# Two-layer mLSTM, SSD and retention network with convolutional feed-forward

A Trainium2 kernel in raw Bass, and a series of changes to it. Each change is traced through the code, then its result is given.

Weight tiles reach the PE in chunks through a ring of four, and each fp32 product is formed from high and low `F32R` parts that accumulate in one of four `gemm` PSUM banks. The sequence-mixing matmuls are a numbered list, `JOBS`: the PE takes job n into `mixb[n % 4]` after job n - 4 has been emptied, raises `mix_done`, and ACT or DVE empties the bank and raises `mix_act` or `mix_dve`. Pool fills constant areas, builds masked operands, and streams the `c_in` and `r_in` states through three `st` slots with one load and one store semaphore per slot. SBUF areas overlap and are reused by phase, so explicit semaphore counts order every write, read, load and store across the engines.

## The inputs

The reference program's inputs, by name, type and shape:

~~~text
x_prompt: float32 [1, 256, 1024]
x_sample: float32 [8, 4, 1024]
state_mlstm_C: float32 [1, 8, 4, 128, 256]
state_mlstm_n: float32 [1, 8, 4, 128]
state_mlstm_m: float32 [1, 8, 4]
state_ssd_conv: float32 [1, 8, 3, 1536]
state_ssd_h: float32 [1, 8, 16, 64, 128]
state_ret_S: float32 [1, 8, 8, 128, 256]
state_ffn_conv: float32 [2, 8, 2, 5632]
norm_mix_g: float32 [2, 1024]
norm_ffn_g: float32 [2, 1024]
norm_final_g: float32 [1024]
even_w_in: float32 [1, 1024, 5656]
mlstm_igate_b: float32 [1, 4]
mlstm_fgate_b: float32 [1, 4]
mlstm_norm_g: float32 [1, 1024]
ssd_conv_w: float32 [1, 4, 1536]
ssd_conv_b: float32 [1, 1536]
ssd_dt_bias: float32 [1, 16]
ssd_A_log: float32 [1, 16]
ssd_D: float32 [1, 16]
ssd_norm_g: float32 [1, 1024]
even_w_out: float32 [1, 2048, 1024]
odd_w_in: float32 [1, 1024, 6144]
ret_norm_g: float32 [1, 2048]
odd_w_out: float32 [1, 2048, 1024]
ffn_w_up: float32 [2, 1024, 5632]
ffn_conv_w: float32 [2, 3, 5632]
ffn_conv_b: float32 [2, 5632]
ffn_w_down: float32 [2, 2816, 1024]
~~~

## The kernel

This version passes the check below. Parts that the changes do not touch are left out, as marked.

~~~python
import math
from contextlib import ExitStack
import numpy as np
import concourse.bass as bass
from concourse import mybir
F32 = mybir.dt.float32
F32R = mybir.dt.float32r
ALU = mybir.AluOpType
ACT = mybir.ActivationFunctionType
P = 128
D = 1024
KD = D // P
TP, NB, TS = 256, 8, 4
NS = NB * TS
T = TP + NS
EPS = 1e-6
AH, AV = 4, 256
CH, CV = 8, 256
BH, BP, BG = 16, 64, 2
HG = BH // BG
GW = HG * BP
KSCALE = P ** -0.5
FF = 2816
KF = FF // P
XB = 12
W1, W2 = 3, 2
CHUNK = 8
RING = 4
BLK = 2 * P + P + NS
LOG_GAMMA = [math.log1p(-2.0 ** (-5.0 - h)) for h in range(CH)]
EVEN = [("q", i) for i in range(AH)] + [("k", i) for i in range(AH)] + [("v", i) for i in range(8)] \
    + [("gates", 0)] + [("og", i) for i in range(8)] + [("z", i) for i in range(8)] \
    + [("xbc", i) for i in range(XB)]
ODD = [("rq", i) for i in range(CH)] + [("rk", i) for i in range(CH)] + [("rv", i) for i in range(16)] \
    + [("rg", i) for i in range(16)]
UP = [("up", i) for i in range(2 * KF)]
OUT = [("out", i) for i in range(KD)]
PHASES = [("even", EVEN, KD), ("even_out", OUT, 16), ("up0", UP, KD), ("down0", OUT, KF),
# ... lines 39 to 48 left out
TILES, START, CHUNKS = plan_tiles()
BY_DVE = ("gates", "out", "rq", "rk")
def last_chunk(t):
    return (TILES[t][4] + TILES[t][3] - 1) // CHUNK
def emptied_by(t):
    return "dve" if TILES[t][1] in BY_DVE else "act"
EMPTIED = []
for _t in range(len(TILES)):
    EMPTIED.append(1 + sum(emptied_by(u) == emptied_by(_t) for u in range(_t)))
JOBS = []
def _jobs():
    def job(name, by):
        JOBS.append((name, by))
    def heads(kind, n):
# ... lines 63 to 77 left out
    for i in range(8):
        job(f"v{i}", "dve")
    for name in ("col0", "col1", "adec", "sdec"):
        job(name, "dve")
    heads("a", AH)
    for i in range(8):
        job(f"xn{i}", "dve")
    for g in range(BG):
        job(f"bn{g}", "act")
    for g in range(BG):
        job(f"cb{g}", "dve")
    for h in range(BH):
        job(f"sbc{h}", "dve")
        if h:
            job(f"say{h - 1}", "act")
    job(f"say{BH - 1}", "act")
    for g in range(BG):
        job(f"si{g}", "dve")
        job(f"sp{g}", "act")
        for b in range(NB):
            job(f"su{g}.{b}", "dve")
    for i in range(8):
        job(f"sy{i}", "dve")
    for g in range(BG):
        job(f"sn{g}", "act")
    job("norm1", "act")
    job("norm2", "act")
    for i in range(16):
        job(f"rv{i}", "dve")
    heads("r", CH)
    job("norm3", "act")
    job("norm4", "act")
_jobs()
JOB = {name: n for n, (name, _) in enumerate(JOBS)}
JOB_EMPTIED = [1 + sum(by == JOBS[n][1] for _, by in JOBS[:n]) for n in range(len(JOBS))]
CONSTS = {}
# ... lines 114 to 118 left out
CONST_W = _at
VECS = {}
# ... lines 121 to 126 left out
VEC_W = _at
CHUNK_READ = []
# ... lines 129 to 137 left out
def build(nc, xin, wts, consts, starts, vecs, sconv, fconv, c_in, r_in, h_in,
          y_out, c_out, cp_out, m_out, sconv_out, h_out, hp_out, r_out, rp_out, f_out):
    ctx = ExitStack()
    with ctx:
        words = nc.sbuf_bytes_remaining // 4 - 32
        at0 = nc.sbuf_base
        ctx.enter_context(nc.sbuf_tensor("arena", [P, words], F32))
        top = at0 + 4 * words
        class Area:
            def __init__(self, at):
                self.at = (at + 31) // 32 * 32
            def take(self, name, shape, dt=F32):
                t = nc.alloc_sbuf_tensor_at(name, shape, dt, offset=self.at)
                self.at += (int(np.prod(shape[1:])) * 4 + 31) // 32 * 32
                assert self.at <= top, name
                return t
# ... lines 154 to 174 left out
        HH = ffn.take("HH", [P, KF, T], F32R)
        HL = ffn.take("HL", [P, KF, T], F32R)
        att = Area(conv.at)
        E = att.take("E", [P, 2, BLK])
# ... lines 179 to 197 left out
        YH = y2.take("YH", [P, 8, T], F32R)
        YL = y2.take("YL", [P, 8, T], F32R)
# ... lines 200 to 206 left out
        ac = even.take("ac", [P, T])
        rsm = even.take("rsm", [P, 6, 16])
        rw = Area(conv.at)
        slab = rw.take("slab", [P, 2, T])
        rows = rw.take("rows", [P, 9, T])
        dg = rw.take("dg", [P, NB, BH])
        resets = rw.take("resets", [P, 2, T])
        assert rw.at <= at_pout
        sd = Area(keep.at)
        rst2 = sd.take("rst2", [P, BG, T])
        xdt = sd.take("xdt", [P, 3, D])
        yn = sd.take("yn", [P, 3, D])
        bnat = sd.take("bnat", [P, 3, BG, P])
        bm = sd.take("bm", [P, NB, BG, P])
        cm = sd.take("cm", [P, BG, NB, NS])
        cbm = sd.take("cbm", [P, BG, BLK])
        E2 = sd.take("E2", [P, 2, BLK])
        ty = sd.take("ty", [P, 2, T])
        itmp = sd.take("itmp", [P, GW])
        pst = sd.take("pst", [P, 2, GW])
        sts = sd.take("sts", [P, NB, GW])
        assert sd.at <= ml.at
        odd = Area(att.at)
        rqT = odd.take("rqT", [P, CH, T])
        rkT = odd.take("rkT", [P, CH, T])
        rvA = odd.take("rvA", [P, 3, CH, CV])
        gT = odd.take("gT", [P, 8, T])
        y3 = Area(att.at)
        RH = y3.take("RH", [P, 8, T], F32R)
        RL = y3.take("RL", [P, 8, T], F32R)
        def const(name):
            at, w = CONSTS[name]
            return cst[:, at:at + w]
        def v(name, i=0, p=P):
            return vec[0:p, VECS[name][0] + i:VECS[name][0] + i + 1]
        ident, ones, mask, dist = (const(n) for n in ("ident", "ones", "mask", "dist"))
        own = const("own").rearrange("p (b l) -> p b l", b=NB)
        mine = const("mine")
        m0 = vec[0:AH, VECS["m0"][0]:VECS["m0"][0] + NB]
        bank = [ctx.enter_context(nc.psum_tensor(f"gemm{i}", [P, 512], F32)) for i in range(4)]
        mixb = [ctx.enter_context(nc.psum_tensor(f"mix{i}", [P, 512], F32)) for i in range(4)]
        def mb(name):
            return mixb[JOB[name] % 4]
        def sem(name):
            return ctx.enter_context(nc.semaphore(name))
        resets_in, scratch_free = sem("resets_in"), sem("scratch_free")
        x_in, const_in, vec_in, sst_in, fst_in = (sem(n) for n in ("x_in", "const_in", "vec_in", "sst_in", "fst_in"))
        raw_in = [sem(f"raw_in{i}") for i in range(RING)]
        st_in = [sem(f"st_in{i}") for i in range(3)]
        st_out = [sem(f"st_out{i}") for i in range(3)]
        sts_in = [sem(f"sts_in{i}") for i in range(NB)]
        sts_out = [sem(f"sts_out{i}") for i in range(NB)]
        pout_out = [sem(f"pout_out{i}") for i in range(2)]
        pst_out, fout_out, small_out, y_stored = (sem(n) for n in ("pst_out", "fout_out", "small_out", "y_stored"))
        act_step, dve_step, pool_step = sem("act_step"), sem("dve_step"), sem("pool_step")
        hi_ready, lo_ready, mid_read = sem("hi_ready"), sem("lo_ready"), sem("mid_read")
        gemm_done, mix_done = sem("gemm_done"), sem("mix_done")
        gemm_act, gemm_dve = sem("gemm_act"), sem("gemm_dve")
        mix_act, mix_dve = sem("mix_act"), sem("mix_dve")
        x_ready, sq_ready, rstd_ready = sem("x_ready"), sem("sq_ready"), sem("rstd_ready")
        h_ready, xhi_ready, xlo_ready = sem("h_ready"), sem("xhi_ready"), sem("xlo_ready")
# ... lines 268 to 277 left out
        class Steps:
            def __init__(self, eng, own_sem):
                self.eng, self.own, self.count, self.last = eng, own_sem, {}, None
            def do(self, ins, s=None):
                s = self.own if s is None else s
                self.count[s.name] = self.count.get(s.name, 0) + 1
                ins.then_inc(s, 1)
                self.last = (s, self.count[s.name])
            def settle(self):
                self.eng.wait_ge(*self.last)
        def wait_tile(eng, t):
            eng.wait_ge(gemm_done, t + 1)
        def wait_tile_empty(eng, t):
            eng.wait_ge(gemm_act if emptied_by(t) == "act" else gemm_dve, EMPTIED[t])
        def wait_job(eng, name):
            eng.wait_ge(mix_done, JOB[name] + 1)
        def wait_empty(eng, name):
            n = JOB[name]
            eng.wait_ge(mix_act if JOBS[n][1] == "act" else mix_dve, JOB_EMPTIED[n])
        def wait_read(eng, c):
            kind, n = CHUNK_READ[c]
            eng.wait_ge(gemm_done if kind == "tile" else mid_read, n)
        def smp(ap):
            return ap[:, TP:T].rearrange("p (b t) -> p b t", b=NB)
        def padded(ap, w, at=0):
            s = at + w + TP
            return ap[:, s:s + NB * (w + TS)].rearrange("p (b t) -> p b t", b=NB)
        def bc(ap, axis, n):
            a = ap.unsqueeze(axis)
            return a.broadcast_to([*a.shape[:axis], n, *a.shape[axis + 1:]])
        YA = ((hH, hL), (YH, YL))
        YR = ((hH, hL), (RH, RL))
        T0 = START["even"]
        XBC0 = T0 + 33
        HEADS = [("a", h, h) for h in range(AH)] + [("r", h, AH + h) for h in range(CH)]
        def state_dram(n, out):
            hg, x = divmod(n, 2)
            kind, h, _ = HEADS[hg]
            t = (c_out if out else c_in) if kind == "a" else (r_out if out else r_in)
            w = AV + 1 if kind == "a" else CV
            return t[h][:, 4 * x:4 * x + 4, :], w
        block = ctx.enter_context(nc.Block())
        @block.sync
        def _(sp):
            sp.dma_start(xT[:], xin).then_inc(x_in, 16)
            sp.dma_start(vec[:], vecs).then_inc(vec_in, 16)
            sp.dma_start(cst[:], consts).then_inc(const_in, 16)
            sp.dma_start(resets[0:BH], starts).then_inc(resets_in, 16)
            for c in range(CHUNKS):
                if c >= RING:
# ... lines 328 to 333 left out
        def _(pe):
# ... lines 335 to 346 left out
                    xh, xl = rhs(k)
                    h = wh[:, c % RING, pos * P:(pos + 1) * P]
                    lo = wl[:, c % RING, pos * P:(pos + 1) * P]
                    mm(out, h, xh, start=(k == 0), stop=False)
                    mm(out, h, xl, start=False, stop=False)
                    last = mm(out, lo, xh, start=False, stop=(k == K - 1))
                    if pos == CHUNK - 1 and k < K - 1:
                        last.then_inc(mid_read, 1)
                last.then_inc(gemm_done, 1)
            turn_of = [0]
            def free_bank(name):
                n = JOB[name]
                assert n == turn_of[0], name
                turn_of[0] += 1
                if n >= 4:
                    wait_empty(pe, JOBS[n - 4][0])
                return mb(name)
            def norm(n):
                out = free_bank(f"norm{n}")[:, 0:T]
                for i in range(KD):
                    pe.wait_ge(sq_ready, KD * n + i + 1)
                    last = mm(out, ones, hF[:, i, :], start=(i == 0), stop=(i == KD - 1))
                last.then_inc(mix_done, 1)
            def normed(k):
                return hH[:, k, :], hL[:, k, :]
            def turn(name, src):
                out = free_bank(name)
# ... lines 374 to 381 left out
            def scores(out, k, q):
                mm(out[:, 0:TP], k[:, 0:P], q[:, 0:TP], start=True, stop=True)
                mm(out[:, TP:TP + P], k[:, P:TP], q[:, P:TP], start=True, stop=True)
                return mm(out[0:NS, TP + P:BLK], k[:, TP:T], q[:, TP:T], start=True, stop=True)
            def head(kind, h, hg, q, k, va, w):
                if kind == "a":
                    out = free_bank(f"abc{h}")
                    mm(out[:, 0:T], ident[0:AH, h:h + 1].broadcast_to([AH, P]), nM[0:AH, :],
                       start=True, stop=True).then_inc(mix_done, 1)
                else:
                    pe.wait_ge(rope_ready, CH + h + 1)
                out = free_bank(f"{kind}sc{h}")
                scores(out, k, q).then_inc(mix_done, 1)
                turn(f"{kind}kn{h}", k)
                s = Sp[:, hg % 2, :]
                wait_empty(pe, f"{kind}sc{h}")
                out = free_bank(f"{kind}o0{h}")
                mm(out[:, 0:w], s[:, 0:P], va(0), start=True, stop=True).then_inc(mix_done, 1)
                out = free_bank(f"{kind}o1{h}")
                mm(out[:, 0:w], s[:, P:TP], va(0), start=True, stop=False)
                mm(out[:, 0:w], s[:, TP:TP + P], va(1), start=False, stop=True).then_inc(mix_done, 1)
                out = free_bank(f"{kind}oi{h}")
                pe.wait_ge(qm_ready, hg + 1)
                for b in range(NB):
                    n = 2 * hg + b // 4
                    pe.wait_ge(st_in[n % 3], 16 * (n // 3 + 1))
                    last = mm(out[0:NS, 0:w], qTm[:, hg % 2, b, :], st[:, n % 3, b % 4, 0:w],
                              start=(b == 0), stop=(b == NB - 1))
                last.then_inc(mix_done, 1)
                out = free_bank(f"{kind}os{h}")
                mm(out[0:NS, 0:w], s[0:NS, TP + P:BLK], va(2)[0:NS], start=True, stop=True).then_inc(mix_done, 1)
                out = free_bank(f"{kind}sp{h}")
                wait_empty(pe, f"{kind}kn{h}")
                mm(out[:, 0:w], kg[:, hg % 2, 0, :], va(0), start=True, stop=False)
                mm(out[:, 0:w], kg[:, hg % 2, 1, :], va(1), start=False, stop=True).then_inc(mix_done, 1)
                for b in range(NB):
                    out = free_bank(f"{kind}ss{h}.{b}")
                    mm(out[:, 0:w], kgm[0:NS, b, :], va(2)[0:NS], start=True, stop=True).then_inc(mix_done, 1)
                pe.wait_ge(yn_ready, hg + 1)
                for i in range(2):
                    turn_back(f"{kind}yt{2 * h + i}", lambda g: num[:, hg % 2, g, i * P:(i + 1) * P])
            def ffn(l):
                norm(2 * l + 1)
                for i in range(2 * KF):
                    tile(START[f"up{l}"] + i, normed, (xlo_ready, KD * (2 * l + 1)) if i == 0 else None)
                for i in range(KD):
                    tile(START[f"down{l}"] + i, lambda k: (HH[:, k, :], HL[:, k, :]),
                         (hidlo_ready, KF * l) if i == 0 else None)
# ... lines 430 to 447 left out
            for h in range(AH):
                head("a", h, h, qT[:, h, :], kT[:, h, :], lambda g: vA[:, g, h, :], AV + 1)
            pe.wait_ge(silu_done, XB)
            for i in range(8):
                turn(f"xn{i}", xbcT[:, i, :])
            for g in range(BG):
                turn(f"bn{g}", xbcT[:, 8 + g, :])
            for g in range(BG):
                out = free_bank(f"cb{g}")
                scores(out, xbcT[:, 8 + g, :], xbcT[:, 10 + g, :]).then_inc(mix_done, 1)
            def say(h):
                out = free_bank(f"say{h}")
                pe.wait_ge(e_ready, h + 1)
# ... lines 461 to 474 left out
            for g in range(BG):
                sl = slice(g * GW, (g + 1) * GW)
                out = free_bank(f"si{g}")
                pe.wait_ge(bm_ready, BG)
                for b in range(NB):
                    pe.wait_ge(sts_in[b], 16 * (g + 1))
# ... lines 481 to 486 left out
                for b in range(NB):
                    out = free_bank(f"su{g}.{b}")
                    mm(out[:, :], bm[0:NS, b, g, :], xdt[0:NS, 2, sl], start=True, stop=True).then_inc(mix_done, 1)
            pe.wait_ge(ynat_ready, BG)
            for i in range(8):
                turn_back(f"sy{i}", lambda g: yn[:, g, i * P:(i + 1) * P])
# ... lines 493 to 519 left out
        def _(eng):
# ... lines 521 to 536 left out
            def norm(n):
                if n == 0:
                    eng.wait_ge(x_in, 16)
                    eng.wait_ge(vec_in, 16)
                else:
                    eng.wait_ge(xlo_ready, KD * n)
                if n in (1, 3):
                    eng.wait_ge(ylo_ready, 16 if n == 1 else 32)
                for i in range(KD):
                    if n:
                        eng.wait_ge(x_ready, KD * (n - 1) + i + 1)
                    s.do(act(hF[:, i, :], xT[:, i, :], ACT.Square), sq_ready)
                wait_job(eng, f"norm{n}")
                s.do(act(rstd[:], mb(f"norm{n}")[:, 0:T], ACT.Ln, scale=1.0 / D, bias=eps), mix_act)
                s.settle()
                s.do(act(rstd[:], rstd[:], ACT.Exp, scale=-0.5), rstd_ready)
                if n == 4:
                    return
                for i in range(KD):
                    eng.wait_ge(h_ready, KD * n + i + 1)
                    s.do(act(hH[:, i, :], hF[:, i, :], ACT.Copy), xhi_ready)
            def y_high(n, dst, src):
                s.do(act(dst, src, ACT.Copy), yhi_ready)
            def head(kind, h, hg, Y, w):
                wait = f"{kind}sc{HEADS[hg - 2][1]}"
                if kind == "a":
                    wait_empty(eng, f"abc{h}")
                    s.do(act(E[:, hg % 2, 0:TP + P], E[:, hg % 2, 0:TP + P], ACT.Exp))
                    s.do(act(E[0:NS, hg % 2, TP + P:BLK], E[0:NS, hg % 2, TP + P:BLK], ACT.Exp), exp_ready)
                else:
                    if h == 0:
                        eng.wait_ge(rope_ready, 2 * CH)
                    if h >= 2:
                        wait_empty(eng, f"rsc{h - 2}")
                    s.do(act(E[:, hg % 2, :], dist, ACT.Exp, scale=LOG_GAMMA[h]), exp_ready)
                if h == 0:
                    eng.wait_ge(zeroed, 3 if kind == "a" else 5)
                if hg >= 2:
                    kk, hh, _ = HEADS[hg - 2]
                    wait_job(eng, f"{kk}yt{2 * hh + 1}")
                for g in range(2):
                    wait_job(eng, f"{kind}o{g}{h}")
                    s.do(act(num[:, hg % 2, g, 0:w], mb(f"{kind}o{g}{h}")[:, 0:w], ACT.Copy), mix_act)
                if hg >= 2:
                    eng.wait_ge(pout_out[hg % 2], 16 * (hg // 2))
                wait_job(eng, f"{kind}sp{h}")
                s.do(act(pout[:, hg % 2, 0:w], mb(f"{kind}sp{h}")[:, 0:w], ACT.Copy), mix_act)
                eng.wait_ge(var_ready, hg + 1)
                s.do(act(sm[:, 5, :], sm[:, 4, :], ACT.Ln, bias=eps))
                s.settle()
                s.do(act(sm[:, 6, :], sm[:, 5, :], ACT.Exp, scale=-0.5), inv_ready)
                for i in range(2):
                    n = 2 * h + i
                    wait_empty(eng, f"{kind}yt{n}")
                    y_high(n, Y[n // 8][0][:, n % 8, :], yF[:, n % 2, :])
            def ffn(l):
                norm(2 * l + 1)
                t0 = START[f"up{l}"]
                eng.wait_ge(zeroed, 4 + 2 * l)
                def silu(j):
                    eng.wait_ge(conv_done, XB + 2 * KF * l + 2 * j + 1)
                    if j >= 2:
                        eng.wait_ge(hid_ready, KF * l + j - 1)
                    s.do(act(sgate[:, j % 2, 0:304], cy[:, 2 * (j % 2), 0:304], ACT.Silu), silu_done)
                def high(j):
                    eng.wait_ge(hid_ready, KF * l + j + 1)
                    s.do(act(HH[:, j, :], hidF[:, j % 3, :], ACT.Copy), hidhi_ready)
                for j in range(KF + 2):
                    if j < KF:
                        for x in range(2):
                            i = 2 * j + x
                            split(last_chunk(t0 + i) + 3)
                            wait_tile(eng, t0 + i)
                            n = XB + 2 * KF * l + i
                            if n >= 4:
                                eng.wait_ge(conv_done, n - 3)
                                eng.wait_ge(tail_done, n - 3)
                            b = bank[(t0 + i) % 4]
                            p = pad[:, n % 4, 1:]
                            s.do(act(p[:, W2:W2 + TP], b[:, 0:TP], ACT.Copy))
                            s.do(act(padded(p, W2)[:, :, W2:], smp(b), ACT.Copy), gemm_act)
                    if 1 <= j <= KF:
                        silu(j - 1)
                    if j >= 2:
                        high(j - 2)
                for i in range(KD):
                    split(last_chunk(START[f"down{l}"] + i) + 3)
            def silu_x(i):
                eng.wait_ge(conv_done, i + 1)
                s.do(act(xbcT[:, i, 0:TP], cy[:, i % 4, 0:TP], ACT.Silu))
                s.do(act(smp(xbcT[:, i, :]), padded(cy[:, i % 4, :], W1, -W1)[:, :, W1:], ACT.Silu), silu_done)
            split(2)
            norm(0)
            eng.wait_ge(zeroed, 1)
            for t in range(T0, START["even_out"]):
                kind, i = TILES[t][1:3]
# ... lines 633 to 664 left out
                elif kind == "xbc":
                    if i >= 4:
                        eng.wait_ge(conv_done, i - 3)
                        eng.wait_ge(tail_done, i - 3)
                    p = pad[:, i % 4, :]
                    s.do(act(p[:, W1:W1 + TP], b[:, 0:TP], ACT.Copy))
                    s.do(act(padded(p, W1)[:, :, W1:], smp(b), ACT.Copy), gemm_act)
                    if i >= 1:
                        silu_x(i - 1)
            silu_x(XB - 1)
            for h in range(AH):
                head("a", h, h, YA, AV + 1)
            eng.wait_ge(scratch_free, 1)
            for g in range(BG):
                wait_job(eng, f"bn{g}")
                b = mb(f"bn{g}")
                s.do(act(bnat[:, 0:2, g, :], b[:, 0:TP].rearrange("p (g n) -> p g n", g=2), ACT.Copy))
                s.do(act(bnat[0:NS, 2, g, :], b[0:NS, TP:TP + P], ACT.Copy), mix_act)
            for h in range(BH + 1):
                if h < BH:
                    wait_empty(eng, f"sbc{h}")
                    s.do(act(E2[:, h % 2, 0:TP + P], E2[:, h % 2, 0:TP + P], ACT.Exp))
                    s.do(act(E2[0:NS, h % 2, TP + P:BLK], E2[0:NS, h % 2, TP + P:BLK], ACT.Exp), exp2_ready)
                if h:
                    wait_job(eng, f"say{h - 1}")
                    b = mb(f"say{h - 1}")
                    sl = slice((h - 1) * BP, h * BP)
                    s.do(act(yn[:, 0:2, sl], b[:, 0:2 * BP].rearrange("p (g n) -> p g n", g=2), ACT.Copy))
# ... lines 693 to 704 left out
            for b in range(NB):
                eng.wait_ge(sts_out[b], 16 * BG)
            for i in range(8):
                eng.wait_ge(yg_ready, i + 1)
# ... lines 709 to 735 left out
        def _(eng):
# ... lines 737 to 749 left out
            def norm(n):
                if n == 0:
                    eng.wait_ge(vec_in, 16)
                eng.wait_ge(rstd_ready, n + 1)
                for i in range(KD):
                    do(stt(out=hF[:, i, :], in0=xT[:, i, :], scalar=v(f"norm{n}", i), in1=rstd[:],
                           op0=ALU.mult, op1=ALU.mult), h_ready if n < 4 else y_ready)
                if n == 4:
                    return
                for i in range(KD):
                    eng.wait_ge(xhi_ready, KD * n + i + 1)
                    do(tt(hL[:, i, :], hF[:, i, :], hH[:, i, :].bitcast(F32), ALU.subtract), xlo_ready)
# ... lines 762 to 774 left out
            def column(s_, i, g):
                n = NS if g == 2 else P
                return cols[0:n, g, P * s_ + i:P * s_ + i + 1]
            def head(kind, h, hg, q, k, Y, w):
# ... lines 779 to 848 left out
                for i in range(2):
                    n = 2 * h + i
                    wait_job(eng, f"{kind}yt{n}")
                    if n >= 2:
                        eng.wait_ge(ylo_ready, (16 if kind == "r" else 0) + n - 1)
                    if kind == "a":
                        gate, gain = hF[:, n, :], v("ag", n)
# ... lines 856 to 872 left out
            def ffn(l):
                norm(2 * l + 1)
                t0 = START[f"up{l}"]
                for j in range(KF + 2):
                    if j < KF:
                        for x in range(2):
                            i = 2 * j + x
                            n = XB + 2 * KF * l + i
                            split(last_chunk(t0 + i) + 3)
                            wait_tile_empty(eng, t0 + i)
                            if x == 0 and j >= 2:
                                eng.wait_ge(silu_done, XB + KF * l + j - 1)
                            convolve(n, pad[:, n % 4, 1:], 304,
                                     [v("fcw", (2 * KF * l + i) * 3 + d) for d in range(3)],
                                     v("fcb", 2 * KF * l + i))
                    if 1 <= j <= KF:
                        p, sl = j - 1, (j - 1) % 2
                        eng.wait_ge(silu_done, XB + KF * l + p + 1)
                        eng.wait_ge(conv_done, XB + 2 * KF * l + 2 * p + 2)
                        if p >= 3:
                            eng.wait_ge(hidlo_ready, KF * l + p - 2)
                        g, u, o = sgate[:, sl, :], cy[:, 2 * sl + 1, :], hidF[:, p % 3, :]
                        do(tt(o[:, 0:TP], g[:, 0:TP], u[:, 0:TP], ALU.mult))
                        do(tt(smp(o), padded(g, W2, -W2)[:, :, W2:], padded(u, W2, -W2)[:, :, W2:],
                              ALU.mult), hid_ready)
                    if j >= 2:
                        p = j - 2
                        eng.wait_ge(hidhi_ready, KF * l + p + 1)
                        do(tt(HL[:, p, :], hidF[:, p % 3, :], HH[:, p, :].bitcast(F32), ALU.subtract), hidlo_ready)
                out_tiles(f"down{l}", 2 * l + 1)
            def gate_rows(t):
# ... lines 904 to 922 left out
                kp, dp = resets[:, 0, :], resets[:, 1, :]
                eng.wait_ge(resets_in, 16)
                scan = nc.vector.tensor_tensor_scan
                cum = rows[a4, 8, :]
# ... lines 927 to 938 left out
                M = rows[a4, 1, :]
# ... lines 940 to 960 left out
            for t in range(T0, START["even_out"]):
                kind, i = TILES[t][1:3]
                split(last_chunk(t) + 3)
                if kind == "gates":
                    eng.wait_ge(zeroed, 2)
                    gate_rows(t)
                if 10 <= t <= 17:
                    n = t - 10
                    if n == 0:
                        eng.wait_ge(zeroed, 2)
                    turned(f"v{n}", lambda g, p: vA[0:p, g, n // 2, (n % 2) * P:(n % 2) * P + P])
                if kind == "xbc" and i >= 1 or t == START["even_out"] - 1:
                    for m in ([i - 1] if t < START["even_out"] - 1 else [i - 1, i]):
                        wait_tile_empty(eng, XBC0 + m)
                        if m >= 4:
                            eng.wait_ge(silu_done, m - 3)
                        convolve(m, pad[:, m % 4, :], 312, [v("scw", m * 4 + d) for d in range(4)], v("scb", m))
            for c in range(2):
                turned(f"col{c}", lambda g, p: cols[0:p, g, c * P:(c + 1) * P])
            wait_job(eng, "adec")
            do(copy(adec[:], mb("adec")[:, 0:AH * NB].rearrange("p (h b) -> p h b", h=AH)), mix_dve)
            wait_job(eng, "sdec")
            do(copy(sdec[:], mb("sdec")[:, 0:NB * BH].rearrange("p (b h) -> p b h", b=NB)), mix_dve)
            settle()
            for h in range(AH):
                head("a", h, h, qT[:, h, :], kT[:, h, :], YA, AV + 1)
            eng.wait_ge(scratch_free, 1)
            for i in range(8):
                wait_job(eng, f"xn{i}")
                b = mb(f"xn{i}")
                dtc = cols[:, :, P + 32 + 2 * i:P + 32 + 2 * i + 2]
                for g in range(3):
                    n = NS if g == 2 else P
                    do(tt(xdt[0:n, g, i * P:(i + 1) * P].rearrange("p (h e) -> p h e", h=2),
                          b[0:n, g * P:(g + 1) * P].rearrange("p (h e) -> p h e", h=2),
                          bc(dtc[0:n, g, :], 2, BP), ALU.mult), mix_dve if g == 2 else None)
            for g in range(BG):
                wait_job(eng, f"cb{g}")
                b = mb(f"cb{g}")
# ... lines 1000 to 1002 left out
            for h in range(BH + 1):
                if h < BH:
                    wait_job(eng, f"sbc{h}")
                    if h >= 2:
                        wait_job(eng, f"say{h - 2}")
                    b, x = mb(f"sbc{h}"), E2[:, h % 2, :]
                    do(ts(x[:, 0:TP], b[:, 0:TP], column(1, h, 0), 0.0, ALU.subtract, ALU.min))
                    do(ts(x[:, TP:TP + P], b[:, P:TP], column(1, h, 1), 0.0, ALU.subtract, ALU.min))
                    do(ts(x[0:NS, TP + P:BLK], b[0:NS, TP:T], column(1, h, 2), 0.0, ALU.subtract, ALU.min), mix_dve)
                if h:
# ... lines 1013 to 1016 left out
                    do(tt(x[0:NS, TP + P:BLK], x[0:NS, TP + P:BLK], c[0:NS, TP + P:BLK], ALU.mult), e_ready)
            wait_job(eng, f"say{BH - 1}")
            for g in range(3):
                n = NS if g == 2 else P
                x = xdt[0:n, g, :].rearrange("p (h e) -> p h e", h=BH)
                do(tt(x, x, bc(cols[0:n, g, P + 96:P + 96 + BH], 2, BP), ALU.mult), xw_ready if g == 2 else None)
            for g in range(BG):
# ... lines 1024 to 1027 left out
                settle()
                wait_empty(eng, f"say{BH - 1}")
                y = yn[0:NS, 2, g * GW:(g + 1) * GW]
                do(tt(y, y, itmp[0:NS, :], ALU.add), ynat_ready)
# ... lines 1032 to 1073 left out
        def _(eng):
            s = Steps(eng, pool_step)
            do, settle = s.do, s.settle
            tt, copy = nc.gpsimd.tensor_tensor, nc.gpsimd.tensor_copy
            eng.dma_start(sst[:], sconv).then_inc(sst_in, 16)
            eng.dma_start(fst[:], fconv).then_inc(fst_in, 16)
            do(nc.gpsimd.memset(pad[:], 0.0), zeroed)
            do(nc.gpsimd.memset(slab[:], 0.0))
            do(nc.gpsimd.memset(cols[:], 1.0))
            do(nc.gpsimd.memset(vA[:, :, :, AV:AV + 1], 1.0), zeroed)
            settle()
            def load(n):
                if n >= 3:
                    eng.wait_ge(st_out[n % 3], 16 * (n // 3))
                src, w = state_dram(n, False)
                eng.dma_start(st[:, n % 3, :, 0:w], src).then_inc(st_in[n % 3], 16)
            def zero_attention():
                do(nc.gpsimd.memset(num[:], 0.0))
                do(nc.gpsimd.memset(mv[:], 0.0), zeroed)
            def fill(n, x, kept, w):
                if n >= 4:
                    eng.wait_ge(conv_done, n - 3)
                do(copy(padded(x, w)[:, :, 0:w], kept), fill_done)
            def keep_rows(n, x, dst, w, t):
                wait_tile_empty(eng, t)
                do(copy(dst[:, 0:w], x[:, TP:TP + w]))
                do(copy(dst[:, w:(NB + 1) * w].rearrange("p (b r) -> p b r", b=NB), padded(x, w)[:, :, TS:TS + w]), tail_done)
            def head(kind, h, hg, q, w):
                sl = hg % 2
                if hg >= 2:
                    kk, hh, _ = HEADS[hg - 2]
                    wait_job(eng, f"{kk}oi{hh}")
                if kind == "r":
                    eng.wait_ge(rope_ready, h + 1)
                    if h == 0:
                        pass
                do(tt(qTm[:, sl], bc(q[:, TP:T], 1, NB), own, ALU.mult), qm_ready)
                if kind == "a":
                    eng.wait_ge(exp_ready, hg + 1)
                    do(tt(E[:, sl, 0:TP + P], E[:, sl, 0:TP + P], mask[:, 0:TP + P], ALU.mult))
                    do(tt(E[0:NS, sl, TP + P:BLK], E[0:NS, sl, TP + P:BLK], mask[0:NS, TP + P:BLK], ALU.mult), w_ready)
                wait_empty(eng, f"{kind}sp{h}")
                eng.dma_start(cp_out[h] if kind == "a" else rp_out[h], pout[:, sl, 0:w]).then_inc(pout_out[sl], 16)
                last = AH if kind == "a" else AH + CH
                for x in range(2):
                    n = 2 * hg + x
                    wait_empty(eng, f"{kind}ss{h}.{4 * x + 3}")
                    dst, _ = state_dram(n, True)
                    eng.dma_start(dst, st[:, n % 3, :, 0:w]).then_inc(st_out[n % 3], 16)
                    if n + 3 < 2 * last:
                        load(n + 3)
            def ffn(l):
                for i in range(2 * KF + 3):
                    n = XB + 2 * KF * l + i
                    if i < 2 * KF:
                        if l == 1 and i == 0:
                            eng.wait_ge(fout_out, 16)
                        fill(n, pad[:, n % 4, 1:], fst[:, l, i, :, :], W2)
                    if i >= 3:
                        m = i - 3
                        keep_rows(n - 3, pad[:, (n - 3) % 4, 1:], fout[:, m, :], W2, START[f"up{l}"] + m)
                eng.wait_ge(tail_done, XB + 2 * KF * (l + 1))
                eng.dma_start(f_out[l], fout[:]).then_inc(fout_out, 16)
            eng.wait_ge(sst_in, 16)
            eng.wait_ge(fst_in, 16)
            eng.wait_ge(const_in, 16)
            for i in range(XB + 3):
                if i < XB:
                    if i >= 4:
                        pass
                    fill(i, pad[:, i % 4, :], sst[:, i], W1)
                if i >= 3:
                    keep_rows(i - 3, pad[:, (i - 3) % 4, :], sout[:, i - 3, :], W1, XBC0 + i - 3)
            eng.wait_ge(slab_ready, 1)
            eng.dma_start(m_out, rsm[0:AH, 1, 0:NB + 1]).then_inc(small_out, 16)
            eng.wait_ge(tail_done, XB)
            eng.dma_start(sconv_out, sout[:]).then_inc(small_out, 16)
            wait_empty(eng, "sdec")
            zero_attention()
            for n in range(3):
                load(n)
            for h in range(AH):
                head("a", h, h, qT[:, h, :], AV + 1)
            eng.wait_ge(ylo_ready, 8)
            for i in range(3):
                eng.wait_ge(st_out[i], 16 * len(range(i, 2 * AH, 3)))
            for i in range(2):
                eng.wait_ge(pout_out[i], 16 * (AH // 2))
            for b in range(NB):
                eng.dma_start(sts[:, b, :], h_in[b][:, 0:GW]).then_inc(sts_in[b], 16)
            eng.wait_ge(silu_done, XB)
            for g in range(BG):
                do(tt(cm[:, g], bc(xbcT[:, 10 + g, TP:T], 1, NB), own, ALU.mult), scratch_free)
            for g in range(BG):
                wait_empty(eng, f"bn{g}")
                do(tt(bm[0:NS, :, g, :], bc(bnat[0:NS, 2, g, :], 1, NB), bc(mine[0:NS], 2, P), ALU.mult), bm_ready)
            for g in range(BG):
                wait_job(eng, f"si{g}")
                for b in range(NB):
                    x = sts[:, b, :].rearrange("p (h e) -> p h e", h=HG)
                    do(tt(x, x, bc(sdec[:, b, g * HG:(g + 1) * HG], 2, BP), ALU.mult), dec_ready)
                wait_empty(eng, f"sp{g}")
                eng.dma_start(hp_out[:, g * GW:(g + 1) * GW], pst[:, g, :]).then_inc(pst_out, 16)
                for b in range(NB):
                    wait_empty(eng, f"su{g}.{b}")
                    eng.dma_start(h_out[b][:, g * GW:(g + 1) * GW], sts[:, b, :]).then_inc(sts_out[b], 16)
                if g + 1 < BG:
                    for b in range(NB):
                        eng.wait_ge(sts_out[b], 16 * (g + 1))
                        eng.dma_start(sts[:, b, :], h_in[b][:, (g + 1) * GW:(g + 2) * GW]).then_inc(sts_in[b], 16)
            eng.wait_ge(pst_out, 16 * BG)
            eng.wait_ge(ylo_ready, 16)
            do(nc.gpsimd.memset(pad[:], 0.0), zeroed)
            settle()
            ffn(0)
            for j in range(2 * CH):
                i = j % CH
                wait_tile_empty(eng, START["odd"] + j)
                do(tt((rqT if j < CH else rkT)[:, i, :], E[:, j % 2, 0:T], Sp[:, j % 2, 0:T], ALU.add), rope_ready)
            zero_attention()
            for n in range(2 * AH, 2 * AH + 3):
                load(n)
            for h in range(CH):
                head("r", h, AH + h, rqT[:, h, :], CV)
            for i in range(3):
                eng.wait_ge(st_out[i], 16 * len(range(i, 2 * (AH + CH), 3)))
            for i in range(2):
                eng.wait_ge(pout_out[i], 16 * ((AH + CH) // 2))
            eng.wait_ge(ylo_ready, 32)
            do(nc.gpsimd.memset(pad[:], 0.0), zeroed)
            settle()
            ffn(1)
            eng.wait_ge(fout_out, 32)
            eng.wait_ge(small_out, 32)
            for b in range(NB):
                eng.wait_ge(sts_out[b], 16 * BG)
def constants():
    c = np.zeros((P, CONST_W), np.float32)
    def put(name, a):
        at, w = CONSTS[name]
        c[:a.shape[0], at:at + w] = a.reshape(a.shape[0], -1)
# ... lines 1215 to 1238 left out
    put("retq", np.exp(lg * (ns % TS + 1)[:, None]))
    return c
def starts():
    first = np.zeros(T)
    first[0] = 1
    first[TP::TS] = 1
    drop = -1e30 * first
    drop[0] = 0
    return np.broadcast_to(np.stack([1 - first, drop]).astype(np.float32), (BH, 2, T))
def launch(**a):
    import concourse.bacc as bacc
    from concourse.bass_utils import run_bass_kernel_spmd
    a = {k: np.asarray(x) for k, x in a.items()}
    def tiled(x):
        return np.moveaxis(x.reshape(*x.shape[:-1], -1, P), -1, 0)
    def paired(x):
        n = x.shape[:-1]
        return np.swapaxes(x.reshape(*n, 2, KF, P), -3, -2).reshape(*n, 2 * KF * P)
    tokens = np.concatenate([a["x_prompt"].reshape(TP, D), a["x_sample"].reshape(NS, D)])
    xin = np.ascontiguousarray(np.swapaxes(tiled(tokens), 1, 2))
    def weight_tiles(w):
        k, n = w.shape
        return w.reshape(k // P, P, n // P, P).transpose(2, 0, 1, 3).reshape(-1, P, P)
    w = a["even_w_in"][0]
    gates = np.zeros((D, P), np.float32)
# ... lines 1264 to 1273 left out
    def put(name, x):
        at, n = VECS[name]
        vecs[:x.shape[0], at:at + n] = x.reshape(x.shape[0], -1)
# ... lines 1277 to 1296 left out
    h_in = a["state_ssd_h"][0].reshape(NB, BH * BP, P).transpose(0, 2, 1)
    ins = {"xin": xin, "wts": wts, "consts": constants(), "starts": starts(), "vecs": vecs, "sconv": sconv, "fconv": fconv,
           "c_in": c_in, "r_in": r_in, "h_in": h_in}
    outs = {"y_out": (P, KD, T), "c_out": (AH, P, NB, AV + 1), "cp_out": (AH, P, AV + 1), "m_out": (AH, NB + 1),
            "sconv_out": (P, XB, 27), "h_out": (NB, P, D), "hp_out": (P, D), "r_out": (CH, P, NB, CV),
            "rp_out": (CH, P, CV), "f_out": (2, P, 2 * KF, 18)}
    ins = {k: np.ascontiguousarray(x) for k, x in ins.items()}
    nc = bacc.Bacc("TRN2", target_bir_lowering=False, num_devices=1)
    args = [nc.dram_tensor(k, x.shape, F32, kind="ExternalInput").ap() for k, x in ins.items()]
    args += [nc.dram_tensor(k, s, F32, kind="ExternalOutput").ap() for k, s in outs.items()]
    build(nc, *args)
    return run_bass_kernel_spmd(nc, [ins], core_ids=[0]).results[0]
def kernel(**inputs):
    r = launch(**inputs)
    def untiled(x):
        return np.moveaxis(x, 0, -1).reshape(*x.shape[1:-1], -1)
    def unpaired(x):
        return np.swapaxes(x.reshape(*x.shape[:-1], KF, 2, P), -3, -2).reshape(x.shape)
    y = untiled(np.swapaxes(r["y_out"], 1, 2))
    c = r["c_out"].transpose(2, 0, 1, 3)
    cp = r["cp_out"]
    m = r["m_out"]
    sc = untiled(np.swapaxes(r["sconv_out"], 1, 2))
    fc = unpaired(untiled(r["f_out"].transpose(1, 0, 3, 2)))
    h = r["h_out"].transpose(0, 2, 1).reshape(NB, BH, BP, P)
    hp = r["hp_out"].T.reshape(1, BH, BP, P)
    return (y[:TP].reshape(1, TP, D), y[TP:].reshape(NB, TS, D),
            cp[None, None, ..., :AV], cp[None, None, ..., AV], m[:, 0][None, None],
            sc[:W1][None, None], hp[None], r["rp_out"][None, None], fc[:, :W2][:, None],
            c[None, ..., :AV], c[None, ..., AV], m[:, 1:].T[None],
            sc[W1:].reshape(1, NB, W1, -1), h[None], r["r_out"].transpose(2, 0, 1, 3)[None],
            fc[:, W2:].reshape(2, NB, W2, -1))
~~~

## The check

Each version is built for the chip and then run in the instruction-level simulator with its race detector on. The run must end, and the outputs must be finite and agree with the reference within bounds. A version can fail by a data race (a PSUM bank conflict among them), a semaphore race, a deadlock, NaN or inf, wrong values, a read of memory that it has not written, or a refusal by the build. The simulator fills memory that was never written with NaN and refuses most reads of bytes that still belong to an earlier tile.

## Change 1, to the kernel above

~~~diff
--- before.py
+++ after.py
@@ -1196,7 +1196,8 @@
             for h in range(CH):
                 head("r", h, AH + h, rqT[:, h, :], CV)
             for i in range(3):
-                eng.wait_ge(st_out[i], 16 * len(range(i, 2 * (AH + CH), 3)))
+                n = max(m for m in range(2 * (AH + CH)) if m % 3 == i)
+                eng.wait_ge(st_out[i], 16 * (n // 3 + 1))
             for i in range(2):
                 eng.wait_ge(pout_out[i], 16 * ((AH + CH) // 2))
             eng.wait_ge(ylo_ready, 32)
@@ -1245,10 +1246,10 @@
     drop = -1e30 * first
     drop[0] = 0
     return np.broadcast_to(np.stack([1 - first, drop]).astype(np.float32), (BH, 2, T))
-def launch(**a):
+def kernel(**inputs):
     import concourse.bacc as bacc
     from concourse.bass_utils import run_bass_kernel_spmd
-    a = {k: np.asarray(x) for k, x in a.items()}
+    a = {k: np.asarray(x) for k, x in inputs.items()}
     def tiled(x):
         return np.moveaxis(x.reshape(*x.shape[:-1], -1, P), -1, 0)
     def paired(x):
@@ -1305,9 +1306,7 @@
     args = [nc.dram_tensor(k, x.shape, F32, kind="ExternalInput").ap() for k, x in ins.items()]
     args += [nc.dram_tensor(k, s, F32, kind="ExternalOutput").ap() for k, s in outs.items()]
     build(nc, *args)
-    return run_bass_kernel_spmd(nc, [ins], core_ids=[0]).results[0]
-def kernel(**inputs):
-    r = launch(**inputs)
+    r = run_bass_kernel_spmd(nc, [ins], core_ids=[0]).results[0]
     def untiled(x):
         return np.moveaxis(x, 0, -1).reshape(*x.shape[1:-1], -1)
     def unpaired(x):
~~~

The change computes the Pool engine's last `st_out` wait counts from the highest load index of each slot, and folds `launch` into `kernel`. Two things are to be checked: whether `16 * (n // 3 + 1)` equals the total that the stores add to each `st_out[i]`, and whether every name in the merged `kernel` body still holds the value that its later uses and inner functions expect.

Pool's `head` stores block `n = 2 * hg + x` for x = 0 and 1, with `.then_inc(st_out[n % 3], 16)`. The `"a"` heads pass `hg` 0 to 3 and the `"r"` heads 4 to 11, so n covers 0 to 23, eight blocks per residue, and each `st_out[i]` ends at 128. The new `max` yields 21, 22 and 23, and `n // 3 + 1` is 8 for each, so the wait is for 128 and the last store of the slot meets it. `load`, `fill`, `head` and `ffn` have an `n` of their own.

`kernel` builds `a` from `inputs`, the dictionary that `launch(**inputs)` received. `y`, `c`, `cp`, `m`, `sc`, `fc`, `h` and `hp` are bound after `run_bass_kernel_spmd` has returned, when `tiled`, `paired`, `put` and `build` have no calls left, so a rebinding reaches no earlier use. `r` is bound before its first read. `untiled` and `unpaired` work on their argument and on `KF` and `P`, the same module values that `paired` reads above them.

Verdict: it passes the check.

Result: the version passed the check.

## Change 2, to the kernel above

~~~diff
--- before.py
+++ after.py
@@ -88,9 +88,7 @@
         job(f"cb{g}", "dve")
     for h in range(BH):
         job(f"sbc{h}", "dve")
-        if h:
-            job(f"say{h - 1}", "act")
-    job(f"say{BH - 1}", "act")
+        job(f"say{h}", "act")
     for g in range(BG):
         job(f"si{g}", "dve")
         job(f"sp{g}", "act")
@@ -213,7 +211,6 @@
         resets = rw.take("resets", [P, 2, T])
         assert rw.at <= at_pout
         sd = Area(keep.at)
-        rst2 = sd.take("rst2", [P, BG, T])
         xdt = sd.take("xdt", [P, 3, D])
         yn = sd.take("yn", [P, 3, D])
         bnat = sd.take("bnat", [P, 3, BG, P])
@@ -224,6 +221,7 @@
         ty = sd.take("ty", [P, 2, T])
         itmp = sd.take("itmp", [P, GW])
         pst = sd.take("pst", [P, 2, GW])
+        rst2 = sd.take("rst2", [P, BG, T])
         sts = sd.take("sts", [P, NB, GW])
         assert sd.at <= ml.at
         odd = Area(att.at)
@@ -353,11 +351,8 @@
                     if pos == CHUNK - 1 and k < K - 1:
                         last.then_inc(mid_read, 1)
                 last.then_inc(gemm_done, 1)
-            turn_of = [0]
             def free_bank(name):
                 n = JOB[name]
-                assert n == turn_of[0], name
-                turn_of[0] += 1
                 if n >= 4:
                     wait_empty(pe, JOBS[n - 4][0])
                 return mb(name)
~~~

The change lists each `say{h}` directly after `sbc{h}` in `JOBS`, moves `rst2` behind `pst`, and drops the order assertion from `free_bank`. Two things are to be checked: whether the PE issues the `sbc` and `say` jobs in the order that `JOBS` now gives, and whether `rst2` and the buffers shifted by its move overlap nothing that is live at the same time.

The kernel above passes with `assert n == turn_of[0], name`, so its PE calls `free_bank` in its own list order: `sbc0`, `sbc1`, `say0`, `sbc2`. The diff edits no PE call and deletes the assertion that would have stopped the build at `sbc1`. With J for `JOB["sbc0"]`, the new list makes `say0` J + 1 and `sbc1` J + 2, and `wait_job` asks for `JOB[name] + 1`.

The PE completes `sbc0` and `sbc1`, which takes `mix_done` to J + 2. Then `say0` waits at `pe.wait_ge(e_ready, h + 1)` for 1. DVE's trip h = 0 skips the `if h:` branch that raises `e_ready`. Trip h = 1 opens with the wait for `sbc1`, now J + 3. Only `say0` can supply that increment, and `say0` needs the `e_ready` at the end of this same trip.

`rst2` takes 2 * 288 * 4 = 2304 bytes; `xdt` to `pst` shift by that and `sts` stays. No semaphore changes there, so PE and DVE wait for each other forever.

Verdict: it deadlocks.

Result: the version deadlocked.

~~~text
DeadlockException: Deadlock detected!
simulate(): machine quiescent with 50 timeline(s) still parked — deadlock:
  core 0 I-11581: parked on SemWait { wait: SyncWait { sync_type: semaphore, id: 146, ant_name: Some("mix_done"), wait_mode: sem_ge_imm, wait_value: Some(100), wait_reg: None }, receive_overhead_ns: 7 }
  core 0 I-11582: parked on DeviceAcquire { device: Engine { engine: DVE, component: WAIT_STAGE }, role: OTHER, parts: DeviceParts { mask: 65535, mode: 0 } }
  core 0 I-11583: parked on DeviceAcquire { device: Engine { engine: DVE, component: WAIT_STAGE }, role: OTHER, parts: DeviceParts { mask: 65535, mode: 0 } }
  core 0 I-11585: parked on DeviceAcquire { device: Engine { engine: DVE, component: WAIT_STAGE }, role: OTHER, parts: DeviceParts { mask: 65535, mode: 0 } }
[cut]
~~~

## Change 3, on top of change 1

~~~diff
--- before.py
+++ after.py
@@ -1190,7 +1190,6 @@
                 i = j % CH
                 wait_tile_empty(eng, START["odd"] + j)
                 do(tt((rqT if j < CH else rkT)[:, i, :], E[:, j % 2, 0:T], Sp[:, j % 2, 0:T], ALU.add), rope_ready)
-            zero_attention()
             for n in range(2 * AH, 2 * AH + 3):
                 load(n)
             for h in range(CH):
~~~

The change removes the `zero_attention()` call that the Pool engine makes before the `"r"` heads. Two things are to be checked: whether `zeroed` can still reach the counts that ACT awaits in `head("r", ...)` and `ffn(1)`, and whether every part of `num` and `mv` that the `"r"` heads read holds finite, correctly ordered data.

Pool raises `zeroed` with the `memset` of `pad`, the `memset` of `vA`, `zero_attention()` before the `"a"` heads, and the `memset` of `pad` before `ffn(0)`. That makes 4 when the `"r"` heads begin. ACT's `head("r", ...)` with h = 0 executes `eng.wait_ge(zeroed, 3 if kind == "a" else 5)`. The next increment is Pool's `memset` of `pad` ahead of `ffn(1)`, which stands behind all eight of Pool's `"r"` heads.

In the first of those, Pool waits at `wait_empty(eng, f"{kind}sp{h}")` before it stores `pout`. The `mix_act` count for `rsp0` includes three ACT copies of this head: two into `num`, one into `pout`. All three follow ACT's wait on `zeroed`. ACT therefore waits for Pool's fifth increment, and Pool waits for copies that ACT never reaches. The wait for 4 + 2 = 6 in `ffn(1)` could not be met either, with five increments in total, but it lies further on.

The contents of `num` and `mv` do not decide: ACT's first `"r"` copy into `num` is already behind the blocked wait, so both engines stop.

Verdict: it deadlocks.

Result: the version deadlocked.

~~~text
DeadlockException: Deadlock detected!
simulate(): machine quiescent with 13 timeline(s) still parked — deadlock:
  Core 0: ACT waits for PL, PL waits for ACT.
  Core 0: ACT is stuck at I-10140 (EventSemaphore, just before kernel.py:579): zeroed (Sem157) is 4 and must be >= 5. PL I-14786 (Memset, kernel.py:1203) would add 1, but comes 54 instructions after I-14686, where PL is stuck.
  Core 0: PL is stuck at I-14686 (DMACopy, kernel.py:1116): mix_act (Sem149) is 37 and must be >= 40. ACT I-10141 (Activation, kernel.py:579) would add 1, but comes 1 instruction after I-10140, where ACT is stuck; 25 more instructions would add to it.
  Core 0: DVE is stuck at I-12951 (TensorScalarPtr, kernel.py:817): mix_done (Sem146) is 183 
~~~
